# A change to a kernel

A Trainium2 kernel in Tile. Each change is traced through the code before it is run; then its result is given, and at the end why.

## The inputs

From the reference program:

~~~python
D_MODEL = 1024
BATCH = 1
SEQ = 512
DEPTH = 2
GRID_W = 64
QBLOCK = 128
NORM_EPS = 1e-6
ROPE_THETA = 10000.0
NEG_INF = -1e30
MLA_HEADS = 8
MLA_Q_RANK = 384
MLA_KV_RANK = 256
MLA_NOPE = 64
MLA_ROPE = 32
MLA_V = 64
DIL_PAIRS = ((128, 1), (512, 4), (2048, 16))
DIL_HALF = 64
DIL_SLOTS = 4
DIL_GROUPS = len(DIL_PAIRS)
DIL_HEADS = DIL_SLOTS * DIL_GROUPS
DIL_HEAD_DIM = 64
GQA_HEADS = 16
GQA_KV_HEADS = 4
GQA_HEAD_DIM = 64
FFN_HIDDEN = -(-8 * D_MODEL // (3 * 256)) * 256
IN_A = MLA_Q_RANK + MLA_KV_RANK + MLA_ROPE
IN_B = 3 * DIL_HEADS * DIL_HEAD_DIM
MIX_IN = IN_A + IN_B
MIX_OUT = MLA_HEADS * MLA_V + DIL_SLOTS * DIL_HEAD_DIM
N_EVEN = (DEPTH + 1) // 2
N_ODD = DEPTH // 2
kernel_name = "hybrid_mla_dilated_axial_gqa_encoder"
_drawn_inputs = setup_inputs
def setup_inputs(seed: int = 0) -> dict:
    key = jax.random.key(seed)
    ks = jax.random.split(key, 18)
    f32 = jnp.float32
    def w(k, shape, fan_in):
        return jax.random.normal(k, shape, f32) * fan_in ** -0.5
    def gain(k, shape):
        return 1.0 + 0.02 * jax.random.normal(k, shape, f32)
    ne, no = N_EVEN, N_ODD
    return {
        "x": jax.random.normal(ks[0], (BATCH, SEQ, D_MODEL), f32),
        "mix_norm_ab": gain(ks[1], (ne, D_MODEL)),
        "w_in_ab": w(ks[2], (ne, D_MODEL, MIX_IN), D_MODEL),
        "mla_q_norm": gain(ks[3], (ne, MLA_Q_RANK)),
        "mla_kv_norm": gain(ks[4], (ne, MLA_KV_RANK)),
        "mla_w_uq": w(ks[5], (ne, MLA_Q_RANK, MLA_HEADS, MLA_NOPE + MLA_ROPE), MLA_Q_RANK),
        "mla_w_ukv": w(ks[6], (ne, MLA_KV_RANK, MLA_HEADS, MLA_NOPE + MLA_V), MLA_KV_RANK),
        "w_out_ab": w(ks[7], (ne, MIX_OUT, D_MODEL), MIX_OUT),
        "mix_norm_c": gain(ks[8], (no, D_MODEL)),
        "gqa_w_q": w(ks[9], (no, D_MODEL, GQA_HEADS * GQA_HEAD_DIM), D_MODEL),
        "gqa_w_kv": w(ks[10], (no, D_MODEL, 2 * GQA_KV_HEADS * GQA_HEAD_DIM), D_MODEL),
        "gqa_q_norm": gain(ks[11], (no, GQA_HEAD_DIM)),
        "gqa_k_norm": gain(ks[12], (no, GQA_HEAD_DIM)),
        "gqa_w_o": w(ks[13], (no, GQA_HEADS * GQA_HEAD_DIM, D_MODEL), GQA_HEADS * GQA_HEAD_DIM),
        "ffn_norm": gain(ks[14], (DEPTH, D_MODEL)),
        "ffn_w_in": w(ks[15], (DEPTH, D_MODEL, 2 * FFN_HIDDEN), D_MODEL),
        "ffn_w_out": w(ks[16], (DEPTH, FFN_HIDDEN, D_MODEL), FFN_HIDDEN),
        "final_norm": gain(ks[17], (D_MODEL,)),
    }
def setup_inputs(seed=0):
    import zlib
    import numpy as np
    out = dict(_drawn_inputs(seed))
    spreads = {}
    factors = {'mix_norm_ab': 8.0,
     'mla_q_norm': 8.0,
     'mla_kv_norm': 8.0,
     'mix_norm_c': 8.0,
     'gqa_q_norm': 8.0,
     'gqa_k_norm': 8.0,
     'ffn_norm': 2.682,
     'final_norm': 2.87}
    for name, (base, spread) in spreads.items():
        noise = np.random.default_rng([zlib.crc32(name.encode()), seed]).standard_normal(out[name].shape)
        drawn = base * np.exp(spread * noise) if base else spread * noise
        out[name] = __import__('jax').numpy.asarray(drawn.astype(out[name].dtype))
    for name, factor in factors.items():
        out[name] = (out[name] * factor).astype(out[name].dtype)
    return out
~~~

## The kernel

This version passes the check below. Parts that the changes do not touch are left out, as marked.

~~~python
import numpy as np
from contextlib import ExitStack
import concourse.bass as bass
import concourse.tile as tile
from concourse import mybir
from concourse.masks import make_identity
from concourse._compat import with_exitstack
F32 = mybir.dt.float32
F32R = mybir.dt.float32r
AF = mybir.ActivationFunctionType
ALU = mybir.AluOpType
AX = mybir.AxisListType
P = 128
T = 512
NT = T // P
DM = 1024
KB = DM // P
EPS = 1e-6
MLA_NOPE, MLA_ROPE, MLA_V = 64, 32, 64
IN_A = 384 + 256 + 32
GQA_G, HD = 4, 64
FF = 2816
FIRST = 2
WCOLS = 1024
AHEAD, LATE = 2, 1
GAHEAD = 3
BANKS = {"acc": 2, "s": 2, "pt": 3, "o": 1}
XTAGS = ("pt", "pt", "o")
QTAGS = ("pt", "pt", "acc")
WARM = 14
HP, NHP = 100, 200
QFIRST = 2
GOUT = {6: (0, 3), 12: (3, 6)}
FILL = [1] * 12 + [2] * 4
PM = ("d12", "d13")
PG = ("d16", "d17", "d18", "d19")
SHUF = [(i + 16) % 32 for i in range(32)]
GAIN_ROWS, GAIN_NAMES = {}, (("mix_norm_ab", 0, 8), ("mix_norm_c", 0, 8), ("ffn_norm", 0, 8), ("ffn_norm", 1, 8),
                             ("mla_q_norm", 0, 3), ("mla_kv_norm", 0, 2), ("final_norm", None, 8))
for _name, _row, _n in GAIN_NAMES + (("gqa_q_norm", 0, 1),):
    GAIN_ROWS[_name, _row] = sum(n for _, _, n in GAIN_NAMES[:len(GAIN_ROWS)])
def lay_gains(inputs):
    rows = [inputs[name] if row is None else inputs[name][row] for name, row, _ in GAIN_NAMES]
    q = inputs["gqa_q_norm"][0]
    return np.concatenate([np.asarray(r).reshape(-1) for r in rows + [q, q]]).reshape(-1, P)
def make_constants():
# ... lines 47 to 49 left out
    def angles(pos, dim):
        fr = (f32(10000.0) ** (-np.arange(0, dim, 2, dtype=f32) / f32(dim))).astype(f32)
        a = (pos.astype(f32)[:, None] * fr[None, :]).astype(f32)
        return np.cos(a).astype(f32), np.sin(a).astype(f32)
    c, s = angles(tok, MLA_ROPE)
    mla = np.stack([np.tile(np.concatenate([c, c], 1).T, (4, 1)),
                    np.tile(np.concatenate([-s, s], 1).T, (4, 1))], 1)
# ... lines 57 to 60 left out
    gqa = np.stack([np.tile(gc.T, (2, 1)), np.tile(gs.T, (2, 1))], 1)
# ... lines 62 to 65 left out
    dist = [(0, np.abs(d4 + 3 - jj), np.abs(d4 + 3 - jj) <= 64) for jj in range(7)]
    dist.append((1, np.abs(d4), np.abs(d4) <= 256))
    dist.append((2, np.abs(d4), d4 % 16 == 0))
    slopes = (f32(2.0) ** (f32(-8.0) * np.arange(1, 13, dtype=f32) / f32(12))).astype(f32)
    bias = np.stack([np.concatenate([np.where(ok, -slopes[4 * g + slot] * d.astype(f32), f32(-1e30))
# ... lines 71 to 77 left out
def encoder_kernel(ctx: ExitStack, tc: tile.TileContext, a, out):
    nc = tc.nc
    x = a["x"]
    sb = ctx.enter_context(tc.tile_pool(name="sb", bufs=1))
    ps = ctx.enter_context(tc.tile_pool(name="ps", bufs=2, space=bass.MemoryType.PSUM))
    dr = ctx.enter_context(tc.tile_pool(name="dr", bufs=1, space=bass.MemoryType.DRAM))
    xsp = dr.tile([KB, P, T], F32, name="xsp")
    def psum(tag):
        return ps.tile([P, 512], F32, tag=tag, bufs=BANKS[tag], name=f"ps_{tag}")
    def U(tag, dt=F32, bufs=1, shape=(P, T), rows=P):
        return sb.tile([rows] + list(shape[1:]), dt, tag=tag, bufs=bufs, name=tag)
    def E(dt=F32):
        return U("e", dt, bufs=4)
    def B(i, dt=F32R):
        return U(f"b{i}", dt, shape=(P, 4, T))
    def tiny(n, tag="tiny", bufs=8):
        return sb.tile([P, n], F32, tag=tag, bufs=bufs, name=tag)
# ... lines 95 to 101 left out
    make_identity(nc, ident)
    ones = U("ones", shape=(P, P))
    nc.vector.memset(ones, 1.0)
    mhalf = U("mhalf", shape=(P, 16))
    nc.vector.memset(mhalf, -0.5)
# ... lines 107 to 110 left out
    for r in range(WARM):
        nc.tensor.transpose(warm[:, (r % 4) * P:(r % 4 + 1) * P], ident, ident)
    def gain(key, k):
        o = GAIN_ROWS[key] + k
        return gcol[:, o:o + 1]
    def load(views, k):
        raw = U("wraw", bufs=2, shape=(P, WCOLS))
        hi = U("whi", F32R, bufs=3, shape=(P, WCOLS))
        lo = U("wlo", F32R, bufs=3, shape=(P, WCOLS))
        n = 0
        for v in views:
            a, b = v.shape[1], v.shape[2]
            nc.sync.dma_start(raw[:, n:n + a * b].rearrange("p (a b) -> p a b", a=a), v)
            n += a * b
        r, h, l = raw[:, :n], hi[:, :n], lo[:, :n]
        nc.scalar.copy(h, r)
        nc.gpsimd.tensor_sub(l, r, h.bitcast(F32))
        if k is None:
            return h, l
        return h.rearrange("p (k n) -> p k n", k=k), l.rearrange("p (k n) -> p k n", k=k)
    def wview(w, k0, k1, n0, n1):
        return w[k0 * P:k1 * P, n0:n1].rearrange("(k p) n -> p k n", p=P)
    def mm3(dst, lhs, rhs, first, last):
        nc.tensor.matmul(dst, lhsT=lhs[0], rhs=rhs[0], start=first, stop=False)
        nc.tensor.matmul(dst, lhsT=lhs[0], rhs=rhs[1], start=False, stop=False)
        nc.tensor.matmul(dst, lhsT=lhs[1], rhs=rhs[0], start=False, stop=last)
    def proj(w, xs, tag="acc"):
        o = psum(tag)
        n = len(xs)
        for k in range(n):
            mm3(o, (w[0][:, k, :], w[1][:, k, :]), xs[k], k == 0, k == n - 1)
        return o
    def split(hi, lo, src):
        nc.scalar.copy(hi, src)
        nc.vector.tensor_sub(lo, src, hi.bitcast(F32))
    class Norm:
        def __init__(self, dst=None):
            self.dst = dst
            self.parts = []
            self.acc = U("nacc", bufs=2)
            self.n = 0
        def square(self, src):
            if self.n == 0:
                nc.scalar.activation(self.acc, src, AF.Square)
            else:
                sq = E()
                nc.scalar.activation(sq, src, AF.Square)
                nc.gpsimd.tensor_add(self.acc, self.acc, sq)
            self.n += 1
        def feed(self, src, g):
            h, l = self.dst[self.n]
            nc.scalar.activation(h, src, AF.Copy, scale=g)
            nc.vector.scalar_tensor_tensor(l, src, g, h.bitcast(F32), op0=ALU.mult, op1=ALU.subtract)
            self.parts.append((h, l))
            self.square(src)
        def columns(self, dim):
            with tc.high_priority(offset=NHP):
                return self.rsqrt(dim)
        def rsqrt(self, dim):
            o = psum("o")
            for c in range(NT):
                nc.tensor.matmul(o[:, c:c + 1], lhsT=self.acc[:, c * P:(c + 1) * P], rhs=ones[:, 0:1],
                                 start=True, stop=True)
            v = tiny(NT)
            nc.vector.tensor_scalar(v, o[:, :NT], 1.0 / dim, EPS, op0=ALU.mult, op1=ALU.add)
            r = tiny(NT, "rcol", 4)
            nc.gpsimd.tensor_tensor(r, v, mhalf[:, :NT], op=ALU.pow)
            return r
        def spread(self, r):
            with tc.high_priority(offset=NHP):
                o = psum("o")
                for c in range(NT):
                    nc.tensor.matmul(o[:, c * P:(c + 1) * P], lhsT=r[:, c:c + 1].to_broadcast([P, P]), rhs=ident,
                                     start=True, stop=True)
                rb = U("rbc", bufs=2)
                nc.scalar.copy(rb, o)
                return rb
    def X():
        return [(U(f"x{k}", F32R), U(f"x{8 + k}", F32R)) for k in range(8)]
    wab = a["w_in_ab"][0]
    def wblock(col):
        return load([wview(wab, 0, KB, col, col + P)], KB)
    def first_block(col, n, tags):
        got = []
        for h in range(2):
            raw = U(tags[h]).rearrange("p (k n) -> p k n", k=4)
            nc.sync.dma_start(raw, wview(wab, 4 * h, 4 * h + 4, col, col + P))
            hi = U(tags[2 + 2 * h], F32R).rearrange("p (k n) -> p k n", k=4)
            if n < P:
                lo = hi[:, :, n:2 * n]
            else:
                lo = U(tags[3 + 2 * h], F32R).rearrange("p (k n) -> p k n", k=4)
            nc.scalar.copy(hi[:, :, 0:n], raw[:, :, 0:n])
            nc.vector.tensor_sub(lo, raw[:, :, 0:n], hi[:, :, 0:n].bitcast(F32))
            got += [(hi[:, k], lo[:, k]) if n == P else hi[:, k, 0:2 * n] for k in range(4)]
        return got
    first_w = []
    for j in range(1, 4):
        if j < 3:
            first_w.append(first_block(384 + (j - 1) * P, P, [f"d{6 * (j - 1) + i}" for i in range(6)]))
        nc.sync.dma_start(xin[j], xv[0, j])
    first_w.append(first_block(640, MLA_ROPE, [f"d{12 + i}" for i in range(6)]))
    norm = Norm(X())
    gps = psum("o")
    nc.tensor.transpose(gps[:, :ng], grow[0:ng, :], ident[0:ng, 0:ng])
    nc.vector.tensor_copy(gcol[:, :ng], gps[:, :ng])
    for k in range(KB):
        pt = psum(XTAGS[k % len(XTAGS)])
        for c in range(NT):
            nc.tensor.transpose(pt[:, c * P:(c + 1) * P], xin[k // 2][:, c, (k % 2) * P:(k % 2 + 1) * P], ident)
        norm.feed(pt, gain(("mix_norm_ab", 0), k))
        xt = E()
        nc.vector.tensor_copy(xt, pt)
        nc.scalar.dma_start(xsp[k], xt)
    xs = norm.parts
    class Steps:
        def __init__(self, ahead, late):
            self.ahead, self.late, self.tiles, self.ends = ahead, late, [], []
            self.fills = []
        def fill(self, n):
            while n > 0 and self.fills:
                if next(self.fills[0], 1):
                    self.fills.pop(0)
                else:
                    n -= 1
        def tile(self, first, second, end=None, n=0):
            with tc.high_priority(offset=HP):
                self.tiles.append((second, first(), end))
                if len(self.tiles) > self.ahead:
                    self.step()
            self.fill(n)
        def step(self):
            second, got, end = self.tiles.pop(0)
            second(got)
            for e in self.ends:
                e[0] -= 1
            if end is not None:
                self.ends.append([self.late, end])
            while self.ends and self.ends[0][0] <= 0:
                self.ends.pop(0)[1]()
        def flush(self):
            with tc.high_priority(offset=HP):
                while self.tiles:
                    self.step()
                for _, end in self.ends:
                    end()
            self.ends = []
            self.fill(1 << 30)
    steps = Steps(AHEAD, LATE)
    def rotate(tags):
        while True:
            for _ in range(3):
                yield lambda: U("p", bufs=3, shape=(P, 6 * P))
            for t in tags:
                yield lambda: U(t)
    def softmax(sc_ps, nscale):
        nm = tiny(4)
        p = next(ptiles)()
        nc.vector.tensor_scalar(p[:, 0:T], sc_ps, nscale, None, op0=ALU.mult, op1=ALU.min, accum_out=nm[:, 0:1])
        nc.scalar.activation(p[:, 0:T], p[:, 0:T], AF.Exp, bias=nm[:, 0:1], scale=-1.0, accum_out=nm[:, 1:2])
        nc.vector.reciprocal(nm[:, 2:3], nm[:, 1:2])
        nc.gpsimd.tensor_scalar(p[:, 0:T], p[:, 0:T], nm[:, 2:3], 1.0, op0=ALU.mult, op1=ALU.mult)
        return p
    def turn(p, pth, ptl, c):
        pt = psum("pt")
        for k in range(NT):
            nc.tensor.transpose(pt[:, k * P:(k + 1) * P], p[:, k * P:(k + 1) * P], ident)
        pv = pt.rearrange("p (k q) -> p k q", k=NT)
        split(pth[:, :, c * P:(c + 1) * P], ptl[:, :, c * P:(c + 1) * P], pv)
    class Heads:
        def __init__(self, dst):
            self.dst, self.open, self.parts = dst, {}, {}
        def put(self, o, blk, half):
            if blk not in self.open:
                self.open[blk] = U("oT", bufs=2)
            d = self.open[blk]
            tmp = sb.tile([64, T], F32, tag="otmp", name="otmp")
            nc.scalar.copy(tmp, o[64:128, :])
            nc.vector.tensor_add(d[64 * half:64 * half + 64, :], o[0:64, :], tmp)
            if half:
                h, l = (U(t, F32R) for t in self.dst[blk])
                nc.vector.tensor_copy(h, d)
                last = len(self.parts) == len(self.dst) - 1
                (nc.vector if last else nc.gpsimd).tensor_sub(l, d, h.bitcast(F32))
                self.parts[blk] = (h, l)
    def pv(vs, pth, ptl, h):
        o = psum("o")
        for k in range(NT):
            nc.tensor.matmul(o, lhsT=vs[k][:, h, :], rhs=pth[:, k, :], start=k == 0, stop=False)
            nc.tensor.matmul(o, lhsT=vs[k][:, h, :], rhs=ptl[:, k, :], start=False, stop=k == NT - 1)
        return o
    def stack(dst, src, j):
        r, q = slice(64 * j, 64 * j + 64), slice(64 - 64 * j, 128 - 64 * j)
        nc.scalar.copy(dst[r, :], src[r, :])
        nc.vector.tensor_sub(dst[q, :], src[r, :], dst[r, :].bitcast(F32))
    def swap(dst, src):
        d, s = dst.bitcast(F32), src.bitcast(F32)
        nc.sync.dma_start(d[0:64, :], s[64:128, :])
        nc.sync.dma_start(d[64:128, :], s[0:64, :])
    oe = [psum("acc"), psum("s"), psum("s")]
    okr = oe[2]
    for k in range(KB):
        for o, w in zip(oe[:2], first_w):
            mm3(o, w[k], xs[k], k == 0, k == KB - 1)
        for i in range(2):
            nc.tensor.matmul(okr[0:64, :], lhsT=first_w[2][k], rhs=xs[k][i],
                             start=k == 0 and i == 0, stop=k == KB - 1 and i == 1)
    rbc = norm.spread(norm.columns(DM))
    nkv = Norm()
    ekv = []
# ... lines 321 to 347 left out
    def finish_latents():
        rq = nq.columns(384)
        nc.vector.tensor_scalar(qsc, rq, -float(MLA_NOPE + MLA_ROPE) ** -0.5, None, op0=ALU.mult)
        rkvb = nkv.spread(nkv.columns(256))
        for k in range(2):
            nc.vector.scalar_tensor_tensor(ekv[k], ekv[k], gain(("mla_kv_norm", 0), k), rkvb,
                                           op0=ALU.mult, op1=ALU.mult)
            split(kvs[k][0], kvs[k][1], ekv[k])
    hd0 = Heads([(f"d{b}", f"d{4 + b}") for b in range(4)] + [("d16", "d17"), ("d18", "d19")])
    for sp in range(2):
        def block(which, g):
            col = IN_A + 768 * which + g * 256 + sp * P
            return proj(wblock(col), xs)
# ... lines 361 to 399 left out
        for j in range(2):
# ... lines 401 to 406 left out
            def first(c, j=j, bias=bias, q1=q1, k1=k1, k2=k2, qf=qf, kf=kf, rows=rows):
# ... lines 408 to 423 left out
                nc.vector.reciprocal(nm[:, 4:5], nm[:, 3:4])
                nc.gpsimd.tensor_scalar(p, p, nm[:, 4:5], 1.0, op0=ALU.mult, op1=ALU.mult)
                return p
            def second(p, c, pth=pth, ptl=ptl, pf=pf):
                cs = slice(c * P, (c + 1) * P)
                turn(p, pth, ptl, c)
                pt = psum("pt")
                for k in range(2):
                    nc.tensor.transpose(pt[:, k * P:(k + 1) * P], p[:, (4 + k) * P:(5 + k) * P], ident)
                nc.scalar.copy(pf[0][:, cs], pt[:, 0:P])
                nc.scalar.copy(pf[1][:, cs], pt[:, P:2 * P])
            def end(sp=sp, j=j, pth=pth, ptl=ptl, pf=pf, v0=v0, vf=vf):
                o = psum("o")
                for k in range(NT):
                    for t in (pth, ptl):
                        nc.tensor.matmul(o, lhsT=v0[k // 2][:, k % 2, j, :], rhs=t[:, k, :],
                                         start=k == 0 and t is pth, stop=False, skip_group_check=True)
                for g in (1, 2):
                    for c in range(NT):
                        cs = slice(c * P, (c + 1) * P)
                        nc.tensor.matmul(o[0:64, cs], lhsT=vf[g][:, c * P + 64 * j:c * P + 64 * j + 64],
                                         rhs=pf[g - 1][:, cs], start=False, stop=g == 2, skip_group_check=True)
                hd0.put(o, 4 + sp, j)
            for c in range(NT):
                steps.tile(lambda: first(c), lambda p, c=c, second=second: second(p, c),
                           end if c == NT - 1 else None)
        steps.flush()
    wuq, wukv = a["mla_w_uq"][0], a["mla_w_ukv"][0]
    def hview(w, k, h0, h1, d0, d1):
        return w[k * P:(k + 1) * P, h0:h1, d0:d1]
    kops = []
    for i in range(2):
        kt = (U(f"x{10 + 4 * i}", F32R, rows=96), U(f"x{11 + 4 * i}", F32R, rows=96))
        for n, t in enumerate(kt):
            nc.sync.dma_start(t[64:96, :].bitcast(F32), krr[32 * n:32 * n + 32, :].bitcast(F32))
        kops.append(kt)
    def mla_half(hf):
        h0 = 4 * hf
# ... lines 462 to 464 left out
        for c in range(NT):
            o = psum("acc")
            ov = o[:, 0:256]
            for k in range(2):
                mm3(ov, [t[:, c * P:(c + 1) * P] for t in kvs[k]],
                    [t[:, k * 256:k * 256 + 256] for t in wvr], k == 0, k == 1)
            split(vs[c][:, :, 0:64], vs[c][:, :, 64:128], ov.rearrange("p (h d) -> p h d", h=4))
        o = psum("acc")
        for k in range(3):
            mm3(o, [t[:, 512 + k * P:640 + k * P] for t in wvr], qs[k], k == 0, k == 2)
        qr, qrs = E(), E()
        nc.scalar.copy(qr, o)
        nc.vector.stream_shuffle(qrs, qr, SHUF)
        nc.gpsimd.tensor_mul(qr, qr, tab[:, 0, :])
        nc.vector.tensor_mul(qrs, qrs, tab[:, 1, :])
        nc.vector.tensor_add(qr, qr, qrs)
# ... lines 481 to 483 left out
    def mla_pair(pi):
        h1 = 2 * pi
        wn = load([hview(wuq, k, h1, h1 + 2, 0, MLA_NOPE) for k in range(3)] +
                  [hview(wukv, k, h1, h1 + 2, 0, MLA_NOPE) for k in range(2)], 5)
        oq = psum("acc")
        for k in range(3):
            mm3(oq, [t[:, k, :] for t in wn], qs[k], k == 0, k == 2)
        ok = psum("acc")
        for k in range(2):
            mm3(ok, [t[:, 3 + k, :] for t in wn], kvs[k], k == 0, k == 1)
        return oq, ok
    def mla_operands(head, oq, ok, qrh, qrl):
        j = head % 2
        kt = kops[j]
        qt = (U(f"x{8 + 4 * j}", F32R, rows=96), U(f"x{9 + 4 * j}", F32R, rows=96))
        rw = slice(64 * j, 64 * j + 64)
        split(qt[0][0:64, :], qt[1][0:64, :], oq[rw, :])
        split(kt[0][0:64, :], kt[1][0:64, :], ok[rw, :])
        for t, r in zip(qt, (qrh, qrl)):
            nc.sync.dma_start(t[64:96, :].bitcast(F32), r[32 * (head % 4):32 * (head % 4) + 32, :].bitcast(F32))
        return qt, kt
    def mla_head(head, vs, qt, kt):
        j = head % 2
        pth, ptl = B(j), B(2 + j)
        def first(c):
            s = psum("s")
            mm3(s, [t[:, c * P:(c + 1) * P] for t in qt], kt, True, True)
            return softmax(s, qsc[:, c:c + 1])
        def end():
            hd0.put(pv(vs, pth, ptl, head % 4), head // 2, head % 2)
        for c in range(NT):
            steps.tile(lambda: first(c), lambda p, c=c: turn(p, pth, ptl, c), end if c == NT - 1 else None)
# ... lines 516 to 518 left out
    def prepare(pi):
        o = mla_pair(pi)
        for j in range(2):
            ops[2 * pi + j] = mla_operands(2 * pi + j, *o, *halves[pi // 2][1:])
# ... lines 523 to 529 left out
    steps.flush()
    def mix_part(xt, wo, heads, part):
        ks = [k for k0, k1 in part for k in range(k0, k1)]
        def get(n):
            return load([wview(wo, k0, k1, n * P, (n + 1) * P) for k0, k1 in part], len(ks)) if n < KB else None
        w = get(0)
        for n in range(KB):
            nw = get(n + 1)
            o = psum("acc")
            for i, k in enumerate(ks):
                mm3(o, (w[0][:, i, :], w[1][:, i, :]), heads.parts[k], i == 0, i == len(ks) - 1)
                if i < len(ks) - 1:
                    yield 0
            nc.vector.tensor_add(xt[n], xt[n], o)
            w = nw
            yield 0
    def mix_last(xt, wo, heads, ks, nr, g):
        ws = [load([wview(wo, k, k + 1, 0, DM)], 1) for k in ks]
        for n in range(KB):
            o = psum("acc")
            for i, k in enumerate(ks):
                mm3(o, [t[:, 0, n * P:(n + 1) * P] for t in ws[i]], heads.parts[k], i == 0, i == len(ks) - 1)
            nc.vector.tensor_add(xt[n], xt[n], o)
            nr.feed(xt[n], gain(g, n))
    def combine(xt, rb, gk):
        cb = {n: [] for n in ("b11", "b21", "b22", "t1", "t2", "t3", "t4")}
        H = T // 2
        for i in range(4):
            g1, g2 = gain(gk, i), gain(gk, i + 4)
            ya, yb = U(f"m{4 + 2 * (i % 2)}"), U(f"m{5 + 2 * (i % 2)}")
            nc.vector.tensor_mul(ya, xt[i], rb)
            nc.vector.tensor_mul(yb, xt[i + 4], rb)
            y11 = E()[:, 0:H]
            tt = U(("tab", "bias")[i % 2], shape=((P, 2, T), (P, 9 * P))[i % 2])
            tt = tt.rearrange("p a b -> p (a b)") if i % 2 == 0 else tt
            nc.scalar.activation(y11, ya[:, 0:H], AF.Copy, scale=g1)
            nc.vector.scalar_tensor_tensor(tt[:, 0:H], ya[:, H:T], g1, y11, op0=ALU.mult, op1=ALU.subtract)
            nc.vector.scalar_tensor_tensor(tt[:, H:T], yb[:, H:T], g2, tt[:, 0:H], op0=ALU.mult, op1=ALU.subtract)
            nc.vector.tensor_sub(tt[:, T:T + H], y11, tt[:, H:T])
            nc.vector.scalar_tensor_tensor(tt[:, T + H:2 * T], yb[:, 0:H], g2, tt[:, H:T],
                                           op0=ALU.mult, op1=ALU.subtract)
            if i % 2 == 0:
                b1 = U(f"d{16 + i}", F32R), U(f"d{17 + i}", F32R)
            bh, bl = (t[:, i % 2 * H:i % 2 * H + H] for t in b1)
            split(bh, bl, y11)
            cb["b11"].append((bh, bl))
            h, l = U(f"d{2 * i}", F32R), U(f"d{2 * i + 1}", F32R)
            nc.scalar.activation(h, yb, AF.Copy, scale=g2)
            nc.vector.scalar_tensor_tensor(l, yb, g2, h.bitcast(F32), op0=ALU.mult, op1=ALU.subtract)
            cb["b21"].append((h[:, 0:H], l[:, 0:H]))
            cb["b22"].append((h[:, H:T], l[:, H:T]))
            for j in range(2):
                h, l = U(f"x{4 * i + 2 * j}", F32R), U(f"x{4 * i + 2 * j + 1}", F32R)
                src = tt[:, j * T:(j + 1) * T]
                nc.scalar.activation(h, src, AF.Copy, scale=-1.0)
                nc.vector.scalar_tensor_tensor(l, src, -1.0, h.bitcast(F32), op0=ALU.mult, op1=ALU.subtract)
                for q in range(2):
                    cb[f"t{2 * j + q + 1}"].append((h[:, q * H:q * H + H], l[:, q * H:q * H + H]))
        return cb
    def seven(w1, f, cb):
        H = T // 2
        def parts(src, hi, lo):
            nc.scalar.copy(hi, src)
            nc.vector.tensor_sub(lo, src, hi.bitcast(F32))
            return hi, lo
        rg = U("wraw", bufs=2, shape=(P, WCOLS))
        nc.sync.dma_start(rg.rearrange("p (k n) -> p k n", k=KB), wview(w1, 0, KB, f * P, (f + 1) * P))
        u1, u2 = U(f"m{4 + 2 * (f % 2)}"), U(f"m{5 + 2 * (f % 2)}")
        for h, u in enumerate((u1, u2)):
            nc.sync.dma_start(u.rearrange("p (k n) -> p k n", k=4),
                              wview(w1, 4 * h, 4 * h + 4, FF + f * P, FF + (f + 1) * P))
        g1, g2 = rg[:, 0:T], rg[:, T:]
        sab = U("tab", shape=(P, 2, T))
# ... lines 603 to 612 left out
        uh, ul = U("oT", F32R, bufs=2), U(("m12", "otmp")[f % 2], F32R)
        nc.scalar.copy(uh, u2)
        nc.gpsimd.tensor_sub(ul, u2, uh.bitcast(F32))
        def product(o, h, l, half, name, first):
            for i in range(4):
                c = slice(half * T + i * P, half * T + (i + 1) * P)
                x = cb[name][i]
                for j, (wt, xp) in enumerate(((h, x[0]), (h, x[1]), (l, x[0]))):
                    nc.tensor.matmul(o[:, 0:H], lhsT=wt[:, c], rhs=xp, start=first and i == 0 and j == 0,
                                     stop=i == 3 and j == 2, skip_group_check=True)
        r1, e = psum("s"), U("p", bufs=3, shape=(P, 6 * P))
        gg, uu = U(f"m{8 + f % 2}"), U(f"m{10 + f % 2}")
        product(r1, gh, gl, 0, "b11", True)
        nc.scalar.copy(e[:, 0:H], r1[:, 0:H])
        yield None
        r2 = psum("acc")
        product(r2, gh, gl, 1, "b21", True)
        nc.vector.tensor_add(gg[:, 0:H], r2[:, 0:H], e[:, 0:H])
        r3 = psum("pt")
        product(r3, ah, al, 0, "t1", True)
        nc.scalar.copy(e[:, T:T + H], r3[:, 0:H])
        product(r1, ah, al, 1, "t2", False)
        nc.scalar.copy(e[:, H:T], r1[:, 0:H])
        product(r3, dh, dl, 0, "b22", False)
        nc.vector.tensor_add(gg[:, H:T], r3[:, 0:H], e[:, H:T])
        nc.scalar.activation(gg, gg, AF.Silu)
        product(r1, dh, dl, 1, "t3", False)
        nc.vector.tensor_add(uu[:, H:T], r1[:, 0:H], e[:, T:T + H])
        yield None
        product(r1, uh, ul, 0, "t4", False)
        nc.vector.tensor_mul(uu[:, 0:H], r1[:, 0:H], gg[:, 0:H])
        nc.vector.tensor_mul(uu[:, H:T], uu[:, H:T], gg[:, H:T])
        yield uu
    def ffn(xt, nr, layer, groups, slot, tail=None):
        w1, w2 = a["ffn_w_in"][layer], a["ffn_w_out"][layer]
        xs, hs = nr.parts, {}
        for f in range(FIRST):
            tags = (("s", "s"), ("pt", "acc"))[f]
            og = proj(load([wview(w1, 0, KB, f * P, (f + 1) * P)], KB), xs, tags[0])
            ou = proj(load([wview(w1, 0, KB, FF + f * P, FF + (f + 1) * P)], KB), xs, tags[1])
            if f == 0:
                rb = nr.spread(nr.columns(DM))
            gg, uu = U(f"m{8 + f % 2}"), U(f"m{10 + f % 2}")
            nc.vector.tensor_mul(gg, og, rb)
            nc.scalar.activation(gg, gg, AF.Silu)
            nc.vector.tensor_mul(uu, ou, rb)
            nc.vector.scalar_tensor_tensor(uu, uu, -1.0, gg, op0=ALU.mult, op1=ALU.mult)
            hs[f] = slot(f)
            split(*hs[f], uu)
            if f == 0:
                cb = combine(xt, rb, ("ffn_norm", layer))
        def finish(f, unit):
            uu = next(unit)
            hs[f] = slot(f)
            split(*hs[f], uu)
        def out_block(f0, f1, n):
            o = proj(load([wview(w2, f0, f1, n * P, (n + 1) * P)], f1 - f0), [hs[f] for f in range(f0, f1)])
            nc.vector.tensor_sub(xt[n], xt[n], o)
        todo, open_ = [], None
        for gi, (f0, f1) in enumerate(groups):
            for f in range(max(f0, FIRST), f1):
                unit = seven(w1, f, cb)
                next(unit)
                if open_ is not None:
                    finish(*open_)
                next(unit)
                open_ = f, unit
                if f > f0:
                    for _ in range(min(len(todo), 4)):
                        out_block(*todo.pop(0))
            if gi == len(groups) - 1:
                while todo:
                    out_block(*todo.pop(0))
                finish(*open_)
                if tail is not None:
                    tail([hs[f] for f in range(f0, f1)], f0)
                    return
                for n in range(KB):
                    out_block(f0, f1, n)
                    yield n
            todo += [(f0, f1, n) for n in range(KB)]
    def slots(after):
        at = {}
        def slot(f):
            if f % 10 < 2 or f >= after:
                m = 2 * (f % 2)
                if f >= after + 2:
                    return U("e", F32R, bufs=4), U("e", F32R, bufs=4)
                return U(f"m{m}", F32R), U(f"m{m + 1}", F32R)
            if f % 2 == 0:
                at[0] = B((f - 2 - f // 10 * 2) // 2 % 4)
            return at[0][:, 2 * (f % 2), :], at[0][:, 2 * (f % 2) + 1, :]
        return slot
    xt = [U(f"d{8 + n}") for n in range(KB)]
    for n in range(KB):
        nc.sync.dma_start(xt[n], xsp[n])
    def split_inputs():
        bx = [B(i) for i in range(4)]
        return Norm([(bx[k // 4][:, k % 4, :], bx[2 + k // 4][:, k % 4, :]) for k in range(KB)])
    for _ in mix_part(xt, a["w_out_ab"][0], hd0, ((0, 3), (4, 6))):
        pass
    nr = split_inputs()
    mix_last(xt, a["w_out_ab"][0], hd0, (3,), nr, ("ffn_norm", 0))
    norm = Norm(X())
    for n in ffn(xt, nr, 0, ((0, 8), (8, 16), (16, 22)), slots(FF // P)):
        norm.feed(xt[n], gain(("mix_norm_c", 0), n))
    xs = norm.parts
    wkv = a["gqa_w_kv"][0]
    wkvs = [[load([wview(wkv, 4 * h, 4 * h + 4, part * 256, part * 256 + 256)], 4) for h in range(2)]
            for part in range(1)]
    ov0 = []
    def kv_block(part, w, c):
        o = psum("s" if part == 0 and c < 3 else "acc")
        ov = o[:, 0:256]
        cs = slice(c * P, (c + 1) * P)
        for k in range(KB):
            mm3(ov, [t[:, cs] for t in xs[k]], [t[:, k % 4, :] for t in w[k // 4]], k == 0, k == KB - 1)
        return ov.rearrange("p (g d) -> p g d", g=GQA_G)
    ov0 = [kv_block(0, wkvs[0], c) for c in range(3)]
    rcol = norm.columns(DM)
    nc.sync.dma_start(sel, a["c_sel"])
    tab = U("tab", shape=(P, 2, T))
    nc.sync.dma_start(tab, a["c_gqa"])
    tk = U("m12", shape=(P, 2, NT, HD))
    nc.sync.dma_start(tk, a["c_gqk"])
    gk = U("grow", shape=(P, P))[:, 0:HD]
    gk_src = a["gqa_k_norm"]
    nc.sync.dma_start(gk, bass.AP(tensor=gk_src.tensor, offset=gk_src.offset, ap=[[0, P], [1, HD]]))
    bke, bks = B(0, F32), B(1, F32)
    ke, ks2 = (t.rearrange("p a b -> p (a b)")[:, 0:1024].rearrange("p (c g d) -> p c g d", c=NT, g=GQA_G)
               for t in (bke, bks))
    vs = [U(f"m{8 + c}", F32R).rearrange("p (g d) -> p g d", g=GQA_G) for c in range(NT)]
    for c in range(NT):
        ov = ov0[c] if c < 3 else kv_block(0, wkvs[0], c)
        nc.scalar.activation(ke[:, c], ov, AF.Copy, scale=rcol[:, c:c + 1])
        nc.scalar.activation(ks2[:, c], ke[:, c], AF.Square)
# ... lines 749 to 759 left out
    krn = tiny(16, "kss", 2)
    nc.gpsimd.tensor_tensor(krn, kss, mhalf, op=ALU.pow)
    nc.vector.tensor_mul(kev, kev, krn.unsqueeze(2).to_broadcast([P, 16, HD]))
    nc.vector.tensor_mul(kev, kev, gk.unsqueeze(1).to_broadcast([P, 16, HD]))
# ... lines 764 to 771 left out
    for pr in range(2):
        pt = psum("pt")
        for c in range(NT):
            nc.tensor.transpose(pt[:, c * P:(c + 1) * P],
                                ke[:, c, 2 * pr:2 * pr + 2, :].rearrange("p g d -> p (g d)"), ident)
        for j in range(2):
            g = 2 * pr + j
            k1.append(U(f"d{g}", F32R))
            k2.append(U(f"d{4 + g}", F32R))
            stack(k1[g], pt, j)
            swap(k2[g], k1[g])
    r2 = tiny(NT, "qsc", 4)
# ... lines 784 to 789 left out
    def qload(blk):
        if blk < KB and blk not in qw:
            qw[blk] = load([wview(wq, 0, KB, blk * P, (blk + 1) * P)], KB)
    def queries(blk):
        qload(blk)
        o = psum("acc")
        w = qw[blk]
        for k in range(KB):
            mm3(o, (w[0][:, k, :], w[1][:, k, :]), xs[k], k == 0, k == KB - 1)
            if k == 4:
                qload(blk + 1)
            if k < KB - 1:
                yield 0
        sq = E()
        nc.scalar.activation(sq, o, AF.Square)
        tp = psum("pt")
        for c in range(NT):
            nc.tensor.matmul(tp[:, 2 * c:2 * c + 2], lhsT=sq[:, c * P:(c + 1) * P], rhs=sel,
                             start=True, stop=True)
        zg, sh = E(), E()
        nc.scalar.activation(zg, o, AF.Copy, scale=gain(("gqa_q_norm", 0), 0))
        nc.vector.stream_shuffle(sh, zg, SHUF)
        early = blk < QFIRST
        nc.gpsimd.tensor_mul(zg, zg, tab[:, 0, :])
        (nc.vector if early else nc.gpsimd).tensor_mul(sh, sh, tab[:, 1, :])
        nc.vector.tensor_add(zg, zg, sh)
        qa, qz = (U(f"m{2 * (blk % 4) + j}", F32R) for j in range(2))
        ql = U("e", F32R, bufs=4)
        nc.scalar.copy(qa, zg)
        (nc.vector if early else nc.gpsimd).tensor_sub(ql, zg, qa.bitcast(F32))
        nc.sync.dma_start(qz[0:64, :].bitcast(F32), qa[64:128, :].bitcast(F32))
        nc.sync.dma_start(qz[64:128, :].bitcast(F32), ql[64:128, :].bitcast(F32))
        nc.sync.dma_start(qa[64:128, :].bitcast(F32), ql[0:64, :].bitcast(F32))
        q1[blk] = qa, qz
        qv = sb.tile([P, NT, 2], F32, tag="qv", bufs=2, name="qv")
        qb = sb.tile([P, NT, 2], F32, tag="qb", bufs=4, name="qb")
        nc.vector.tensor_mul(qv, tp[:, 0:8].rearrange("p (c h) -> p c h", c=NT),
                             r2.unsqueeze(2).to_broadcast([P, NT, 2]))
        nc.vector.tensor_scalar(qv, qv, 1.0 / HD, EPS, op0=ALU.mult, op1=ALU.add)
        nc.gpsimd.tensor_tensor(qb, qv, mhalf[:, 0:8].rearrange("p (c h) -> p c h", c=NT), op=ALU.pow)
        nc.vector.tensor_mul(qb, qb, rs.unsqueeze(2).to_broadcast([P, NT, 2]))
        qsc[blk] = qb
        yield 0
    def attend(head, n):
        g, blk, j = head // 4, head // 2, head % 2
        pth, ptl = B(head % 2), B(2 + head % 2)
        def first(c):
            cs = slice(c * P, (c + 1) * P)
            s = psum("s")
            nc.tensor.matmul(s, lhsT=q1[blk][j][:, cs], rhs=k1[g], start=True, stop=False)
            nc.tensor.matmul(s, lhsT=q1[blk][j][:, cs], rhs=k2[g], start=False, stop=True)
            return softmax(s, qsc[blk][:, c, j:j + 1])
        def end(head=head, pth=pth, ptl=ptl):
            hd1.put(pv(vs, pth, ptl, g), head // 2, head % 2)
        for c in range(NT):
            steps.tile(lambda: first(c), lambda p, c=c, pth=pth, ptl=ptl: turn(p, pth, ptl, c),
                       end if c == NT - 1 else None, n)
    ptiles = rotate(PG)
    steps = Steps(GAHEAD, LATE)
    for b in range(QFIRST):
        for _ in queries(b):
            pass
    steps.fills = [queries(b) for b in range(QFIRST, KB)]
    for head in range(16):
        if head in GOUT:
            steps.fills.append(mix_part(xt, a["gqa_w_o"][0], hd1, (GOUT[head],)))
        attend(head, FILL[head])
    steps.flush()
    nr = split_inputs()
    mix_last(xt, a["gqa_w_o"][0], hd1, (6, 7), nr, ("ffn_norm", 1))
    def tokens_out(hs, f0):
        w2 = a["ffn_w_out"][1]
        gb = U("tab", shape=(P, 2, T))
        fn = a["final_norm"]
        nc.sync.dma_start(gb, bass.AP(tensor=fn.tensor, offset=fn.offset, ap=[[0, P], [1, DM]])
                          .rearrange("p (h n) -> p h n", h=2))
        res = {}
        for c in range(NT):
            for h in range(2):
                pt = psum("pt")
                for n in range(4):
                    nc.tensor.transpose(pt[:, n * P:(n + 1) * P], xt[4 * h + n][:, c * P:(c + 1) * P], ident)
                res[c, h] = U(f"d{16 + c}") if h == 0 else U(("x7", "x15", "oT", "oT")[c], bufs=(1, 1, 2, 2)[c])
                nc.scalar.copy(res[c, h], pt)
        ws = []
        for i in range(len(hs)):
            raw = U("wraw", bufs=2, shape=(P, WCOLS))
            nc.sync.dma_start(raw, w2[(f0 + i) * P:(f0 + i + 1) * P, :])
            t = B((i + 3) % 4)
            r = raw.rearrange("p (h n) -> p h n", h=2)
            nc.scalar.copy(t[:, 0:2], r)
            nc.vector.tensor_sub(t[:, 2:4], r, t[:, 0:2].bitcast(F32))
            ws.append([(t[:, h], t[:, 2 + h]) for h in range(2)])
        ov = out.rearrange("b (m c) d -> (b c) m d", c=NT)
        for c in range(NT):
            ss = tiny(2)
            ys = []
            for h in range(2):
                o = psum(("acc", "s")[h])
                for i in range(len(hs)):
                    mm3(o, [t[:, c * P:(c + 1) * P] for t in hs[i]], ws[i][h], i == 0, i == len(hs) - 1)
                y = res[c, h]
                nc.vector.tensor_sub(y, y, o)
                sq = U("p", bufs=3, shape=(P, 6 * P))[:, 0:T]
                nc.scalar.activation(sq, y, AF.Square, accum_out=ss[:, h:h + 1])
                nc.vector.tensor_mul(y, y, gb[:, h])
                ys.append(y)
            with tc.high_priority(offset=NHP):
                v, r = tiny(1), tiny(1)
                nc.vector.tensor_add(v, ss[:, 0:1], ss[:, 1:2])
                nc.vector.tensor_scalar(v, v, 1.0 / DM, EPS, op0=ALU.mult, op1=ALU.add)
                nc.gpsimd.tensor_tensor(r, v, mhalf[:, 0:1], op=ALU.pow)
            nc.scalar.activation(ys[0], ys[0], AF.Copy, scale=r)
            nc.scalar.dma_start(ov[c][:, 0:T], ys[0])
            nc.vector.tensor_scalar(ys[1], ys[1], r, None, op0=ALU.mult)
            nc.sync.dma_start(ov[c][:, T:], ys[1])
    for _ in ffn(xt, nr, 1, ((0, 8), (8, 14), (14, 18), (18, 22)), slots(18), tokens_out):
        pass
_INS = ['x', 'w_in_ab', 'mla_w_uq', 'mla_w_ukv', 'w_out_ab', 'gqa_w_q', 'gqa_w_kv', 'gqa_k_norm', 'gqa_w_o',
        'ffn_w_in', 'ffn_w_out', 'final_norm']
def kernel(**inputs):
    import concourse.bacc as _bacc
    from concourse.bass_utils import run_bass_kernel_spmd as _run
    nc = _bacc.Bacc("TRN2", target_bir_lowering=False, num_devices=1)
    arrays, args = {}, {}
    feeds = {name: np.ascontiguousarray(inputs[name]) for name in _INS}
    feeds.update(make_constants())
    feeds["gains"] = lay_gains(inputs)
    for name, v in feeds.items():
        arrays[f"in_{name}_dram"] = v
        args[name] = nc.dram_tensor(f"in_{name}_dram", v.shape, mybir.dt.from_np(v.dtype), kind="ExternalInput").ap()
    out = nc.dram_tensor("out_0_dram", (1, T, DM), F32, kind="ExternalOutput").ap()
    with tile.TileContext(nc, schedule_with_timeline_sim=True) as tc:
        encoder_kernel(tc, args, out)
    r = _run(nc, [arrays], core_ids=[0])
    return r.results[0]["out_0_dram"]
~~~

## The check

Each version is built for the chip and then run in the instruction-level simulator with its race detector on. The run must end, and the outputs must be finite and agree with the reference within bounds. A version can fail by a data race, a semaphore race, a deadlock, NaN or inf, wrong values, a read of memory that it has not written, or a refusal by the build. The simulator fills memory that was never written with NaN and refuses most reads of bytes that still belong to an earlier tile. Tile gives a tile its slot at its first write; tiles of one tag take their slots in the order in which the code first writes them, while other ready work may be reordered; a deadlock over slots is found when the kernel is built. The race detector takes semaphore waits and drains, with what follows from them, as order. Queue order serves between TensorE's matmuls and transposes, except in the row-tile case below; on another engine it does not order a compute instruction's write after an earlier compute instruction's read, whatever the distance. It also counts as data races, when nothing orders them, two engines on one PSUM bank and 32-partition quadrant, reads included; two matmuls from different row tiles of one tiling mode into one bank and quadrant; and two Pool instructions in which different Q7 cores both read or both write the same 16 partitions, the cores being counted from each operand's start partition. A wait on an engine's compute instruction covers its earlier compute instructions. Most reads of SBUF or PSUM bytes last written under another tensor's name are refused, padding included.

## Change 1, to the kernel above

~~~diff
--- before.py
+++ after.py
@@ -20,7 +20,7 @@
 IN_A = 384 + 256 + 32
 GQA_G, HD = 4, 64
 FF = 2816
-FIRST = 2
+FIRST = 4
 WCOLS = 1024
 AHEAD, LATE = 2, 1
 GAHEAD = 3
@@ -148,6 +148,7 @@
             self.dst = dst
             self.parts = []
             self.acc = U("nacc", bufs=2)
+            self.sums = [self.acc]
             self.n = 0
         def square(self, src):
             if self.n == 0:
@@ -155,7 +156,10 @@
             else:
                 sq = E()
                 nc.scalar.activation(sq, src, AF.Square)
-                nc.gpsimd.tensor_add(self.acc, self.acc, sq)
+                if self.n == KB - 1:
+                    self.sums.append(sq)
+                else:
+                    nc.gpsimd.tensor_add(self.acc, self.acc, sq)
             self.n += 1
         def feed(self, src, g):
             h, l = self.dst[self.n]
@@ -169,8 +173,9 @@
         def rsqrt(self, dim):
             o = psum("o")
             for c in range(NT):
-                nc.tensor.matmul(o[:, c:c + 1], lhsT=self.acc[:, c * P:(c + 1) * P], rhs=ones[:, 0:1],
-                                 start=True, stop=True)
+                for j, t in enumerate(self.sums):
+                    nc.tensor.matmul(o[:, c:c + 1], lhsT=t[:, c * P:(c + 1) * P], rhs=ones[:, 0:1],
+                                     start=j == 0, stop=j == len(self.sums) - 1)
             v = tiny(NT)
             nc.vector.tensor_scalar(v, o[:, :NT], 1.0 / dim, EPS, op0=ALU.mult, op1=ALU.add)
             r = tiny(NT, "rcol", 4)
@@ -184,6 +189,7 @@
                                      start=True, stop=True)
                 rb = U("rbc", bufs=2)
                 nc.scalar.copy(rb, o)
+                self.spread_ps = o
                 return rb
     def X():
         return [(U(f"x{k}", F32R), U(f"x{8 + k}", F32R)) for k in range(8)]
@@ -559,7 +565,7 @@
             ya, yb = U(f"m{4 + 2 * (i % 2)}"), U(f"m{5 + 2 * (i % 2)}")
             nc.vector.tensor_mul(ya, xt[i], rb)
             nc.vector.tensor_mul(yb, xt[i + 4], rb)
-            y11 = E()[:, 0:H]
+            y11 = U("p", bufs=3, shape=(P, 6 * P))[:, 0:H]
             tt = U(("tab", "bias")[i % 2], shape=((P, 2, T), (P, 9 * P))[i % 2])
             tt = tt.rearrange("p a b -> p (a b)") if i % 2 == 0 else tt
             nc.scalar.activation(y11, ya[:, 0:H], AF.Copy, scale=g1)
@@ -647,7 +653,7 @@
         w1, w2 = a["ffn_w_in"][layer], a["ffn_w_out"][layer]
         xs, hs = nr.parts, {}
         for f in range(FIRST):
-            tags = (("s", "s"), ("pt", "acc"))[f]
+            tags = (("s", "s"), ("pt", "acc"))[f % 2]
             og = proj(load([wview(w1, 0, KB, f * P, (f + 1) * P)], KB), xs, tags[0])
             ou = proj(load([wview(w1, 0, KB, FF + f * P, FF + (f + 1) * P)], KB), xs, tags[1])
             if f == 0:
@@ -660,7 +666,7 @@
             hs[f] = slot(f)
             split(*hs[f], uu)
             if f == 0:
-                cb = combine(xt, rb, ("ffn_norm", layer))
+                cb = combine(xt, nr.spread_ps, ("ffn_norm", layer))
         def finish(f, unit):
             uu = next(unit)
             hs[f] = slot(f)
@@ -691,16 +697,16 @@
                     out_block(f0, f1, n)
                     yield n
             todo += [(f0, f1, n) for n in range(KB)]
-    def slots(after):
+    def slots(order):
         at = {}
         def slot(f):
-            if f % 10 < 2 or f >= after:
-                m = 2 * (f % 2)
-                if f >= after + 2:
-                    return U("e", F32R, bufs=4), U("e", F32R, bufs=4)
-                return U(f"m{m}", F32R), U(f"m{m + 1}", F32R)
+            place = order[f // 2]
+            if place == "e":
+                return U("e", F32R, bufs=4), U("e", F32R, bufs=4)
+            if place == "m":
+                return U(f"m{2 * (f % 2)}", F32R), U(f"m{2 * (f % 2) + 1}", F32R)
             if f % 2 == 0:
-                at[0] = B((f - 2 - f // 10 * 2) // 2 % 4)
+                at[0] = B(place)
             return at[0][:, 2 * (f % 2), :], at[0][:, 2 * (f % 2) + 1, :]
         return slot
     xt = [U(f"d{8 + n}") for n in range(KB)]
@@ -714,7 +720,7 @@
     nr = split_inputs()
     mix_last(xt, a["w_out_ab"][0], hd0, (3,), nr, ("ffn_norm", 0))
     norm = Norm(X())
-    for n in ffn(xt, nr, 0, ((0, 8), (8, 16), (16, 22)), slots(FF // P)):
+    for n in ffn(xt, nr, 0, ((0, 8), (8, 16), (16, 22)), slots(("m", "e", 0, 1, 2, 3, "m", "e", 0, 1, 2))):
         norm.feed(xt[n], gain(("mix_norm_c", 0), n))
     xs = norm.parts
     wkv = a["gqa_w_kv"][0]
@@ -875,7 +881,7 @@
         for i in range(len(hs)):
             raw = U("wraw", bufs=2, shape=(P, WCOLS))
             nc.sync.dma_start(raw, w2[(f0 + i) * P:(f0 + i + 1) * P, :])
-            t = B((i + 3) % 4)
+            t = B((i + 2) % 4)
             r = raw.rearrange("p (h n) -> p h n", h=2)
             nc.scalar.copy(t[:, 0:2], r)
             nc.vector.tensor_sub(t[:, 2:4], r, t[:, 0:2].bitcast(F32))
@@ -903,7 +909,7 @@
             nc.scalar.dma_start(ov[c][:, 0:T], ys[0])
             nc.vector.tensor_scalar(ys[1], ys[1], r, None, op0=ALU.mult)
             nc.sync.dma_start(ov[c][:, T:], ys[1])
-    for _ in ffn(xt, nr, 1, ((0, 8), (8, 14), (14, 18), (18, 22)), slots(18), tokens_out):
+    for _ in ffn(xt, nr, 1, ((0, 8), (8, 14), (14, 18), (18, 22)), slots(("m", "e", 0, 1, 2, 3, "m", 0, 1, "m", "e")), tokens_out):
         pass
 _INS = ['x', 'w_in_ab', 'mla_w_uq', 'mla_w_ukv', 'w_out_ab', 'gqa_w_q', 'gqa_w_kv', 'gqa_k_norm', 'gqa_w_o',
         'ffn_w_in', 'ffn_w_out', 'final_norm']
~~~

### Trace

1. Hunks in order.
- `FIRST = 4`: four hidden blocks per layer go through the direct path.
- `Norm`: a list `self.sums`. The eighth square (`self.n == KB - 1`) stays in its "e" tile rather than being added by Pool.
- `rsqrt`: one or two matmuls per column of the "o" bank.
- `spread`: its PSUM tile is kept as `self.spread_ps`.
- `combine`: `y11` moves from tag "e" to tag "p" (bufs=3), and `rb` becomes the PSUM tile.
- `ffn`: the PSUM tags are indexed by `f % 2`.
- `slots`: an explicit table of "m", "e" or a B index per pair of blocks, with new tables for both layers.
- `tokens_out`: `B((i + 2) % 4)`.

2. Does the two-term sum in `rsqrt` accumulate properly? With two tiles, column c gets a matmul with `start=j == 0`, then one with start False and stop True. For c=0, start clears the bits of the bank, column 0 is overwritten and its bits are set, and the second matmul adds. For c=1, start clears bits again but not data, as the Trainium skill's PSUM page states, so column 0 keeps its finished sum. Column 3 ends likewise. No group is open while another starts, and TensorE writes land in issue order. The operands are fp32 [128,128] slices of `acc` and `sq`, the same type as before. With one tile (the norms over 3 and 2 blocks never reach n=7) start and stop are both true, as in the old code. The total is the same sum of eight squares, because `acc` receives n=0..6 and `sq` is n=7.

3. Can holding the last `sq` starve tag "e" (4 slots)? There are three uses.
- First norm: k=7 takes `sq`, then `xt = E()`, whose slot frees after its DMA. The next step in the code is the `oe` matmuls and `norm.columns(DM)`, with no printed E request in between.
- `nr` in each layer: `mix_last` feeds eight. Then f=0 runs two projections and `nr.columns`. `gg` and `uu` are m tags, so no "e" comes before the reader.
- The GQA norm: feeds from the last group, then loads, `ov0` and `norm.columns`; again no E. The third `ov0` tile shares two "s" banks and needs `rcol` first, but the matmuls of `columns` depend only on `acc` and `sq`, whose producers are already complete or ready, so they can go ahead.

The release of `sq` depends on the matmuls, which Tile tracks as accessors.

4. `combine(xt, nr.spread_ps, ...)`: is a PSUM operand legal, and is it live? `nc.vector.tensor_mul(ya, xt[i], rb)` has one SBUF and one PSUM input, which the PSUM page allows (at most one from PSUM). Eight reads are made, for i=0..3, with `ya` and `yb`. The tile is [128,512] fp32, fully written by four transposing matmuls, c=0..3. Could ScalarE's `nc.scalar.copy(rb, o)` meet a VectorE read in that bank? It is one tile and one tensor, and Tile serialises same-bank accesses by two engines. The other readers in f=0 use the SBUF `rb`, which is still returned.

Tag "o" has one bank, now held through `combine`. Does a later "o" writer stand in front of those reads? In `ffn` the printed lines request only "s", "pt" and "acc". The next "o" in layer 0 is `norm.columns` after the whole layer; in layer 1 the tail requests none. The first "o" tile, from `columns`, is released by the `v` read before `spread` writes. No cycle forms.

5. `y11 = U("p", bufs=3, shape=(P, 6 * P))[:, 0:H]`: the shape equals the other "p" tiles. i=0,1,2 take three slots. i=3 waits for i=0's `y11` readers: the `tt` op, the `tensor_sub` and `split(bh, bl, y11)`, all earlier in code and independent of i=3. The attention tiles in "p" end at `steps.flush()`, and `seven`'s `e` comes later. ScalarE writes columns 0..255, and only those are read.

6. The direct path for f=2,3. `(("s","s"),("pt","acc"))[f % 2]` gives "s","s" for f=2 and "pt","acc" for f=3. At f=2 both "s" banks carry the f=0 products, released by the two multiplies with `rb`, which come before in code. `gg` and `uu` for f=2 reuse m8 and m10 after f=0's split. `xs` lives in B(0..3) from `split_inputs` and is now read until f=3. Is any B tile rewritten earlier? `hs[0]`, `hs[1]` are m tiles and `hs[2]`, `hs[3]` are "e"; the first B write is `hs[4]`, by `finish(4)` during trip f=5, after the f=3 projections. `combine` writes d, x, m4..m7, tab and bias, not B.

7. The "e" slots are now all four occupied: `hs[2]` takes two, `hs[3]` two. They are read by the group 0 `out_block`s, issued four at f=9 and four at f=10. Does anything request "e" between? Printed parts of `seven` use wraw, m, tab, oT, m12/otmp and p. Lines 603 to 612, which place `gh, gl, ah, al, dh, dl`, are left out; an E there would hang, but nothing printed shows one. In layer 0 order[7]="e" serves f=14,15: `finish(14)` is in trip 15, after group 0's outputs. Its readers are issued at f=17,18, before `norm.feed` squares request E.

8. Layer 0 table by hand: 0,1 m; 2,3 e; 4,5 B0; 6,7 B1; 8,9 B2; 10,11 B3; 12,13 m; 14,15 e; 16,17 B0; 18,19 B1; 20,21 B2. The reuse of m at `finish(12)` (trip 13) follows group 0's last output at trip 10. B0 at `finish(16)` (trip 17) likewise. `at[0]` is set at each even f, and `finish` runs in order, so an odd f uses its pair's tile: indices 0,1 for even and 2,3 for odd. Every pair index 0..10 exists.

9. Layer 1 table: 12,13 m; 14,15 B0; 16,17 B1; 18,19 m; 20,21 e. `finish(14)` is in trip 15; B0 was last read by group 0 at trip 10. `finish(18)` in trip 19 needs m freed by group (8,14): outputs at trips 15 and 16. `finish(20)` in trip 21 needs "e", free since trip 10. Group (14,18) outputs run at trips 19 and 20, so `todo` is empty by the tail.

10. The tail: hs 18..21 are in m0..m3 and "e". `B((i + 2) % 4)` gives B2, B3, B0, B1. B2 and B3 held f=8..11, read at trips 15,16; B0 and B1 held f=14..17, read at trips 19,20. No live data is displaced, and the tail requests no "e".

11. Values: f=2,3 computed directly use the same formula and sign as f=0,1 (`scalar_tensor_tensor` by -1.0, then subtraction into `xt`). `seven` now starts at f=4 with f-dependent offsets only, and group 0's trips 4..7 leave `open_` at 7, finished in trip 8. F32R "e" tiles are written by `split` at F32R, as f=20,21 already were. No new tag adds space.

12. No fault follows from the printed lines. The riskiest new access is the full occupation of tag "e" by blocks 2 and 3, closed by the group 0 `out_block`s at trips 9 and 10 preceding every printed later request. The remaining doubt is the hidden part of `seven`. The forecast is a pass.

Verdict before the run: it passes the check (chance of passing: 87 in 100).

### Result

The version passed the check. It also gave the right result on a Trainium2 chip.

## Why change 1 passed

A near version was refused by the build:

~~~text
AssertionError: tensor_tensor: in0 and in1 cannot both be in PSUM; an instruction reads at most one non-scalar input from PSUM (copy one to SBUF first)
  line 930, in kernel: encoder_kernel(tc, args, out)
  line 724, in encoder_kernel: for n in ffn(xt, nr, 0, ((0, 8), (8, 16), (16, 22)), slots(("m", "e", 0, 1, 2, 3, "m", "e", 0, 1, 2))):
  line 663, in ffn: nc.vector.tensor_mul(gg, og, rb)
~~~

From that version to this one:

~~~diff
--- before.py
+++ after.py
@@ -182,5 +182,5 @@
             nc.gpsimd.tensor_tensor(r, v, mhalf[:, :NT], op=ALU.pow)
             return r
-        def spread(self, r, copy=True):
+        def spread(self, r):
             with tc.high_priority(offset=NHP):
                 o = psum("o")
@@ -188,8 +188,7 @@
                     nc.tensor.matmul(o[:, c * P:(c + 1) * P], lhsT=r[:, c:c + 1].to_broadcast([P, P]), rhs=ident,
                                      start=True, stop=True)
-                if not copy:
-                    return o
                 rb = U("rbc", bufs=2)
                 nc.scalar.copy(rb, o)
+                self.spread_ps = o
                 return rb
     def X():
@@ -659,5 +658,5 @@
             ou = proj(load([wview(w1, 0, KB, FF + f * P, FF + (f + 1) * P)], KB), xs, tags[1])
             if f == 0:
-                rb = nr.spread(nr.columns(DM), False)
+                rb = nr.spread(nr.columns(DM))
             gg, uu = U(f"m{8 + f % 2}"), U(f"m{10 + f % 2}")
             nc.vector.tensor_mul(gg, og, rb)
@@ -668,5 +667,5 @@
             split(*hs[f], uu)
             if f == 0:
-                cb = combine(xt, rb, ("ffn_norm", layer))
+                cb = combine(xt, nr.spread_ps, ("ffn_norm", layer))
         def finish(f, unit):
             uu = next(unit)
~~~

The easiest place to break was the hand-over of the spread PSUM tile. `nc.vector.tensor_mul(gg, og, rb)` and `nc.vector.tensor_mul(uu, ou, rb)` already take a projection in PSUM as one input, so `rb` must be in SBUF. This version keeps that: `spread` runs `nc.scalar.copy(rb, o)` and returns `rb`, while `self.spread_ps = o` keeps the bank only for `combine(xt, nr.spread_ps, ...)`. There `xt[i]` and `xt[i + 4]` are SBUF tiles, so each multiply has one PSUM input.

The near version called `nr.spread(nr.columns(DM), False)`. With `copy=False`, `if not copy: return o` made `rb` itself the PSUM tile. The message names the resulting line, `tensor_mul(gg, og, rb)`, and the rule: at most one non-scalar input from PSUM. The PSUM page of the Trainium skill gives the same limit for VectorE and adds that the chip reads the second as zeros with no error; the builder refuses it first. The near version never reached a run.

The other risk, blocks 2 and 3 filling all four "e" slots, does no harm because the group 0 `out_block` calls read them at trips 9 and 10, before the printed later requests.

The trace in hindsight. The forecast was right. Step 4 decided it: "one SBUF and one PSUM input" for `combine`, and the other readers "use the SBUF `rb`, which is still returned". That is the distinction the near version lost.

No step's conclusion is false, but two sentences are loose. Step 8 says `at[0]` is set at each even f, while the code sets it only at an even f whose place is a B index, since "m" and "e" return first. Step 6's list of what `combine` writes omits the "p" tile of step 5. The recounted trips, slots and B indices in steps 6 to 10 agree with the code.

Step 2 says the norms over 3 and 2 blocks never reach n=7; their feeding lines are left out. Step 7 left open whether lines 603 to 612 of `seven` take "e". The pass settles that no slot deadlock or refusal arises from them, and the chip result that the values are right there.

To carry over. When a change hands a PSUM tile on in place of its SBUF copy, list every VectorE instruction that reads that name and check that its other tensor input is not in PSUM too.
